# A change to a kernel

A Trainium2 kernel in Tile. Each change is traced through the code before it is run; then its result is given, and at the end why.

## The inputs

From the reference program:

~~~python
D_MODEL = 1024
BATCH = 1
SEQ = 256
DEPTH = 2
HEAD_DIM = 64
N_SB = 6
N_DSA = 6
N_IDX = 8
IDX_DIM = 64
TOPK_MAX = 256
N_HG = 4
HG_DK = 128
HG_DV = 64
D_FF = 4 * D_MODEL
ROPE_THETA = 500000.0
ROT_DIM = HEAD_DIM // 4
Q_BLOCK = 128
HG_CHUNK = 64
EPS = 1e-6
F_MIN = 1e-12
NEG = -1e30
W_SB = N_SB * HEAD_DIM
W_DSA = N_DSA * HEAD_DIM
W_HF = N_HG * HG_DK
W_HV = N_HG * HG_DV
IDX_SCALE = (IDX_DIM * N_IDX) ** -0.5
SPLITS = (W_SB, W_SB, W_SB,
          W_DSA, HEAD_DIM, HEAD_DIM,
          N_IDX * IDX_DIM, IDX_DIM, N_IDX,
          W_HF, W_HF, W_HV, W_HV,
          D_MODEL, D_MODEL, D_MODEL)
D_IN = sum(SPLITS)
DEPTH_2 = 1
MEM_LEN = 256
GRID_W = 64
NA_HEADS = D_MODEL // (2 * HEAD_DIM)
NA_WIN_ROWS = 8
NA_WIN_COLS = 16
DIL_PAIRS = ((128, 1), (512, 4), (2048, 16))
DIL_GROUPS = len(DIL_PAIRS)
DIL_HEADS_PER_GROUP = D_MODEL // (4 * HEAD_DIM)
DIL_HEADS = DIL_GROUPS * DIL_HEADS_PER_GROUP
DIL_BLOCK = 128
MEM_HEADS = 4
T5_BUCKETS = 32
T5_MAX_DIST = 1024
def setup_inputs(seed=0):
    out = dict(first_inputs(seed))
    for name, value in second_inputs(seed + 1).items():
        if name != "x":
            out[name + "_2"] = value
    return out
def setup_inputs(seed=0):
    import zlib
    import numpy as np
    out = dict(_drawn_inputs(seed))
    spreads = {}
    factors = {'norm_mix': 3.234,
     'qn_dsa': 5.829,
     'kn_dsa': 6.961,
     'hgrn_lb': 3.562,
     'hgrn_onorm': 4.469,
     'g_mix_2': 8.0,
     'qk_gain_2': 4.251,
     't5_table_2': 4.041,
     'g_mem_2': 8.0,
     'b_r1_2': 64.0,
     'b_r2_2': 34.768,
     'na_rpb_2': 4.558,
     'g_ffn_2': 8.0}
    for name, (base, spread) in spreads.items():
        noise = np.random.default_rng([zlib.crc32(name.encode()), seed]).standard_normal(out[name].shape)
        drawn = base * np.exp(spread * noise) if base else spread * noise
        out[name] = jnp.asarray(drawn.astype(out[name].dtype))
    for name, factor in factors.items():
        out[name] = (out[name] * factor).astype(out[name].dtype)
    return out
~~~

## The kernel

This version passes the check below. Parts that the changes do not touch are left out, as marked.

~~~python
import math
from contextlib import ExitStack
import numpy as np
import concourse.bass as bass
import concourse.tile as tile
from concourse import mybir
from concourse._compat import with_exitstack
F32 = mybir.dt.float32
F32R = mybir.dt.float32r
BF16 = mybir.dt.bfloat16
U8 = mybir.dt.uint8
U32 = mybir.dt.uint32
# ... lines 13 to 17 left out
T = 256
D = 1024
# ... lines 20 to 26 left out
NE = 32
# ... lines 28 to 40 left out
C_MIX, C_MLP, C_MIX2, C_FFN2, C_MEM, C_LB, C_ON, C_QK, N_COLS = 0, 16, 32, 40, 48, 56, 64, 66, 72
R_QN, R_KN, R_BR, N_ROWS = 0, 128, 256, 292
def _constants():
    i = np.arange(128)
    c = {}
# ... lines 46 to 52 stand in the diff
    for h in LEVELS:
        m = np.zeros((128, 128))
        for p in range(128):
            r = p // (2 * h) * 2 * h + h - 1
            if p > r:
# ... lines 58 to 72 left out
    at, o = {}, 0
    order = [k for k in c if k not in LATE] + list(LATE)
    for k in order:
        at[k] = (o, c[k].shape[1])
        o += c[k].shape[1]
    return at, np.concatenate([np.asarray(c[k], np.float32) for k in order], axis=1)
LATE = ("lev", "sel", "suffix")
CONST_AT, CONSTS = _constants()
N_KEEP = CONST_AT["lev"][0]
class Core:
    def __init__(self, tc, ctx, a, ring=4):
        self.tc, self.nc, self.a, self.ctx = tc, tc.nc, a, ctx
        nc = self.nc
        self.const = ctx.enter_context(tc.tile_pool(name="const", bufs=1))
        self.tiny = ctx.enter_context(tc.tile_pool(name="tiny", bufs=6))
        self.ring = ctx.enter_context(tc.tile_pool(name="ring", bufs=ring))
        self.dram = ctx.enter_context(tc.tile_pool(name="dram", bufs=1, space=bass.MemoryType.DRAM))
# ... lines 90 to 96 stand in the diff
        self.tasks, self.of_table, self.set = [], [], None
    def open_dense(self, low, high):
        pool = lambda ctx, name, bufs, **side: ctx.enter_context(
            self.tc.tile_pool(name=name, bufs=bufs, reuse_waits="tile", **side))
        self.p8 = pool(self.ctx, "p8", 3, side="right")
        self.split_p = pool(low, "split", 4, side="right")
        self.xt = pool(self.ctx, "xt", 1)
        self.p4 = pool(self.ctx, "p4", 8)
        self.p2 = pool(high, "p2", 10)
# ... lines 106 to 112 stand in the diff
    def t4(self, name, dt=F32):
        return self.p4.tile([128, 1024], dt, tag="s4", name=name)
    def t2(self, name, dt=F32):
        return self.p2.tile([128, 512], dt, tag="s2", name=name)
    def load_consts(self):
        nc = self.nc
        x = self.a["x"].rearrange("(t p) d -> p t d", p=128)
        for t in range(2):
            nc.sync.dma_start(self.x[:, t], x[:, t])
        nc.sync.dma_start(self.cst[:, :128], self.a["consts"][:, :128])
# ... lines 123 to 129 stand in the diff
    def step(self):
        for task in list(self.tasks):
            task[2] += task[1]
            while task[2] >= 1:
                task[2] -= 1
# ... lines 135 to 137 left out
    def until(self, reached):
        while not reached():
            assert self.tasks
            self.step()
    def run(self, chunks):
        for _ in self.stream(chunks):
            self.step()
        self.until(lambda: not self.tasks)
    def c(self, name):
        o, n = CONST_AT[name]
        return self.cst[:, o:o + n]
    def ps(self, name="ps"):
        return self.psum.tile([128, 512], F32, tag="ps", name=name)
    def load(self, src, kt, n):
        w = self.ring.tile([128, 2048], F32, tag="w", name="w")
        v = w[:, :kt * n].rearrange("p (k n) -> p k n", n=n)
        if len(src.shape) == 2:
            self.nc.sync.dma_start(v, src.rearrange("(k p) n -> p k n", p=128))
        else:
            for g in range(src.shape[1]):
                m = src.shape[2]
                self.nc.sync.dma_start(v[:, :, g * m:g * m + m], src[:, g].rearrange("(k p) n -> p k n", p=128))
        return v
    def split(self, v):
        nc, k, n = self.nc, v.shape[1], v.shape[2]
# ... lines 163 to 169 left out
    def split_rows(self, v):
        k = v.shape[1]
# ... lines 172 to 184 left out
    def stream(chunks):
        cur = None
        for nxt in chunks:
# ... lines 188 to 193 left out
    def mark(act):
        yield
        act()
    def proj_rows(self, src, n, xs, kt, done, by_tile=False):
# ... lines 198 to 201 left out
        def chunk(k0, k1):
            w, cut = self.split_rows(src() if callable(src) else self.load(src[k0 * 128:k1 * 128], k1 - k0, n))
# ... lines 204 to 219 left out
    def proj_cols(self, src, n, xs, kt, done, early=None):
# ... lines 221 to 227 left out
        def chunk(i):
            blocks = min(per, nb - i)
            v = self.load(src[:, i * 128:(i + blocks) * 128], kt, blocks * 128)
# ... lines 231 to 252 left out
    def rstd(self, out, ms):
        nc = self.nc
        self.tc.keep_in_program_order(nc.gpsimd.tensor_scalar(out, ms, EPS, None, op0=ALU.add))
# ... lines 256 to 263 left out
    def norm(self, gain):
        nc = self.nc
        parts, ready = [], set()
        def task(t):
# ... lines 268 to 272 left out
            ms, rs = self.small(1, "ms"), self.small(1, "rs")
# ... lines 274 to 299 left out
    def late_norm(self, gain, rows=None, parts=None):
        nc = self.nc
        parts, ready = parts or [], []
        rows = rows or [self.x[:, t] for t in range(2)]
# ... lines 304 to 322 left out
        def factor(t, rs=None):
            junk = self.t4("junk")
            ms, rs = self.small(1, "ms"), rs or self.small(1, "rs")
            nc.scalar.activation(junk, rows[t], AF.Square, scale=1.0 / 32, accum_out=ms)
            self.rstd(rs, ms)
            return rs
# ... lines 329 to 331 left out
    def to_parts(self, hi, lo, ps, gain=None):
        if gain is None:
            self.nc.scalar.activation(hi, ps, AF.Copy)
            self.nc.vector.tensor_sub(lo, ps, hi)
        else:
            self.nc.scalar.activation(hi, ps, AF.Identity, scale=gain)
            self.nc.vector.scalar_tensor_tensor(lo, ps, gain, hi, op0=ALU.mult, op1=ALU.subtract)
    def add_x(self, t, c0, ps, factor=None):
        x = self.x[:, t, c0:c0 + ps.shape[1]]
        if factor is None:
            self.nc.vector.tensor_add(x, x, ps)
        else:
            self.nc.vector.scalar_tensor_tensor(x, ps, factor, x, op0=ALU.mult, op1=ALU.add)
    def heads_T(self, out, nb, get, wait=0, order=None, gain=None):
        nc = self.nc
        copy = dict(func=AF.Copy) if gain is None else dict(func=AF.Identity, scale=gain)
        for _ in range(wait):
            yield
        for b0 in range(0, nb, 2):
            m = min(2, nb - b0)
            ps = self.ps().rearrange("p (m t) -> p m t", m=2)
            for b in range(m):
                for t in range(2):
                    ins = nc.tensor.transpose(ps[:, b, t * 128:t * 128 + 128], get(t, b0 + b), self.c("ident"))
                    if b0 == b == t == 0:
                        self.tc.keep_in_program_order(ins)
            for b in range(m):
                o = order and order[b0 + b]
                if o:
                    nc.scalar.activation(out[:, b0 + b].rearrange(o[1], **o[2]), ps[:, b].rearrange(o[0], **o[2]), **copy)
                elif order:
                    nc.scalar.activation(out[:, b0 + b], ps[:, b], **copy)
            if not order:
                nc.scalar.activation(out[:, b0:b0 + m], ps[:, :m], **copy)
            yield
    def softmax(self, lg, raw=None):
        nc, m = self.nc, lg.shape[1]
        mx, sm, rc = self.small(m, "mx"), self.small(m, "sm"), self.small(m, "rc")
        src, scale = (lg, 1.0) if raw is None else (raw, 0.125)
        nc.vector.tensor_reduce(mx, src, axis=AX.X, op=ALU.max, negate=True)
        if raw is not None:
            nc.vector.tensor_scalar(mx, mx, scale, None, op0=ALU.mult)
        for j in range(m):
            self.act(lg[:, j], src[:, j], AF.Exp, bias=mx[:, j:j + 1], scale=scale, accum_out=sm[:, j:j + 1])
        yield
        nc.vector.reciprocal(rc, sm)
        for j in range(m):
            nc.vector.tensor_scalar(lg[:, j], lg[:, j], rc[:, j:j + 1], None, op0=ALU.mult)
        yield
    def table(self, name):
# ... lines 382 to 384 left out
        load = self.nc.scalar.preload_act_table_set if isinstance(name, str) else self.nc.scalar.preload_act_table
        ins = self.tc.keep_in_program_order(load(name))
        for of in self.of_table:
# ... lines 388 to 401 left out
class Memory:
    def __init__(self, core, km, vm):
        self.k, self.nc, self.km, self.vm = core, core.nc, km, vm
    def load(self):
        k, a = self.k, self.k.a
        self.rows = [k.t4("mem") for _ in range(2)]
        for t in range(2):
            self.nc.scalar.dma_start(self.rows[t], a["mem"][t * 128:t * 128 + 128])
    def norm(self):
        k = self.k
        parts = [k.blocks(k.t8(n, F32R).rearrange("p (k t) -> p k t", t=T)) for n in ("memh", "meml")]
        self.xs = k.late_norm(C_MEM, self.rows, parts)
# ... lines 414 to 418 left out
        self.rs = [k.tiny.tile([128, 1], F32, tag="rs_mem", name="rs_mem", bufs=2) for _ in range(2)]
        for t in range(2):
            self.xs.factor(t, self.rs[t])
    def project(self):
        k, nc, a = self.k, self.nc, self.k.a
        raw = {}
        def done(t, ps):
# ... lines 426 to 428 left out
            nc.scalar.activation(x, ps[:, :256], AF.Copy, scale=self.rs[t])
            nc.scalar.activation(sq, x, AF.Square, scale=0.125)
            nc.scalar.activation(self.vm[:, t], ps[:, 256:], AF.Copy, scale=self.rs[t])
            ms, rs = k.small(4, "ms"), k.small(4, "rs")
            nc.vector.tensor_reduce(ms, sq.rearrange("p (h n) -> p h n", n=64), axis=AX.X, op=ALU.add)
            k.rstd(rs, ms)
            xh = x.rearrange("p (h n) -> p h n", n=64)
            nc.vector.tensor_mul(xh, xh, rs[:, :, None].to_broadcast([128, 4, 64]))
            if t:
                k.start(k.heads_T(self.km, 2, lambda t, b: raw["k"][:, 0, t, b * 128:b * 128 + 128], WAIT_X["km"],
                                  gain=k.cols[:, C_QK + 5:C_QK + 6]))
        return k.proj_rows(a["w_mem_kv_2"], 512, lambda t=None, k=8: self.xs(t), 8, done)
class First:
    def __init__(self, core, ctx):
        self.k, self.nc, tc = core, core.nc, core.tc
        self.t8, self.t4, self.t2 = core.t8, core.t4, core.t2
# ... lines 445 to 450 stand in the diff
            for i in range(o, o + n, 512):
                self.raw.append(self.t2("raw")[:, :min(512, o + n - i)])
                self.k.tc.keep_in_program_order(
                    self.nc.gpsimd.dma_start(self.raw[-1], self.k.a["consts"][:, i:i + self.raw[-1].shape[1]]))
    def prepare(self):
        k, nc = self.k, self.nc
        self.lev = self.once.tile([128, 1536], F32R, name="lev")
        self.sel = self.once.tile([128, 192], U8, name="sel")
        self.sums = self.once.tile([128, 2, 128], F32R, name="sums")
# ... lines 460 to 464 left out
        e = self.once.tile([128, 4, 4], F32, name="e_lb")
        self.lb = self.once.tile([128, 2, 4], F32, name="lb")
        self.oml = self.once.tile([128, 2, 4], F32, name="oml")
# ... lines 468 to 478 left out
        nc.vector.tensor_scalar(self.oml, self.lb, -1.0, 1.0, op0=ALU.mult, op1=ALU.add)
    def hgrn_project(self, l, w, xs):
        k, nc = self.k, self.nc
        st = {}
        def tile(name):
            if name not in st:
                st[name] = self.t4(name).rearrange("p (h t) -> p h t", h=4)
            return st[name]
# ... lines 487 to 490 left out
        def f_done(i, ps):
            f = self.t2("sf").rearrange("p (h t) -> p h t", h=2)
            k.sigmoid(f, ps)
            for j in range(2):
                h = i + j
                nc.vector.tensor_scalar(f[:, j], f[:, j], self.oml[:, l, h:h + 1], self.lb[:, l, h:h + 1],
                                        op0=ALU.mult, op1=ALU.add)
            nc.vector.tensor_scalar(tile("hk")[:, i:i + 2], f, -1.0, 1.0, op0=ALU.mult, op1=ALU.add)
# ... lines 499 to 509 left out
        return ([k.mark(lambda: k.table(AF.Sigmoid))] + k.proj_rows(w[:, 3272:3784], 512, xs, 8, v_done)
                + k.proj_cols(w[:, 2760:3272], 512, xs, 8, f_done)
                + k.proj_cols(w[:, 2248:2760], 512, xs, 8, q_done) + [k.mark(begin)])
    def hgrn(self, l, st):
# ... lines 514 to 544 left out
        def scale(t, lev):
# ... lines 546 to 550 left out
            for half, src in ((0, hk), (1, hq)):
                zz = z[:, :, j].rearrange("p h (b u w) -> p h b u w", u=2, w=hw)[:, :, :, half]
                ss = src[:, :, tok].rearrange("p h (b u w) -> p h b u w", u=2, w=hw)[:, :, :, half]
                if half == 0 and lev < 2:
                    k.tc.keep_in_program_order(nc.gpsimd.tensor_mul(zz, zz, ss))
# ... lines 556 to 588 left out
        order = [(t, lev) for t in range(2) for lev in range(8)]
# ... lines 590 to 597 left out
        for i, (t, lev) in enumerate(order):
            ps = products(t, lev)
            if i + 4 < 16:
                nxt = order[i // 4 * 4 + 4]
# ... lines 602 to 608 left out
            if i + 2 < 16:
                scale(*order[i + 2])
# ... lines 611 to 629 left out
        ms, rs = k.small(8, "ms"), k.small(8, "rs")
        nc.vector.tensor_reduce(ms, sq.rearrange("p t h n -> p (t h) n"), axis=AX.X, op=ALU.add)
        k.rstd(rs, ms)
        yield
        og = o.rearrange("p t h n -> p (t h) n")
        nc.vector.tensor_mul(og, og, rs[:, :, None].to_broadcast([128, 8, 64]))
# ... lines 636 to 642 left out
        for m in range(2):
            for t in range(2):
                ins = nc.tensor.transpose(ps[:, m, t * 128:t * 128 + 128], ot[:, t, m * 128:m * 128 + 128], k.c("ident"))
                if m == t == 0:
                    k.tc.keep_in_program_order(ins)
        k.to_parts(hi, lo, ps, k.cols[:, C_ON + l:C_ON + l + 1])
        self.out["hg"] = k.blocks(hi), k.blocks(lo)
    def rope(self, x, n, t):
# ... lines 651 to 655 left out
        wide = lambda v: v[:, None, :].to_broadcast([128, n, v.shape[1]])
# ... lines 657 to 660 left out
    def dsa_project(self, l, w, xs):
        k, nc = self.k, self.nc
        st = {}
        def qk_done(i):
            def done(t, ps):
                if i == 0 and t == 0:
                    st["qk"] = self.t4("qk").rearrange("p (t h n) -> p t h n", t=2, h=8)
                    st["dv"] = self.once.tile([128, 2, 64], F32, name="dv")
# ... lines 669 to 677 left out
                nc.vector.tensor_reduce(st["ms", t][:, h[0]:h[1]], sq, axis=AX.X, op=ALU.add)
                if i:
                    nc.scalar.activation(st["dv"][:, t], ps[:, 192:], AF.Copy)
                    st["rs", t] = k.small(7, "rs")
                    k.rstd(st["rs", t], st["ms", t])
            return done
        def i1_done(t, ps):
            if t == 0:
                st["iqk"] = [self.t4(f"iqk{t}") for t in range(2)]
                st["iw"] = self.once.tile([128, 2, 8], F32, name="iw")
            nc.scalar.activation(st["iqk"][t][:, :292], ps, AF.Copy)
        def i2_done(t, ps):
            x = st["iqk"][t]
            nc.scalar.activation(x[:, 292:576], ps[:, :284], AF.Copy)
            nc.vector.tensor_scalar(st["iw"][:, t], ps[:, 284:292], IDX_SCALE, None, op0=ALU.mult)
# ... lines 693 to 700 left out
    def dsa(self, l, st):
# ... lines 702 to 704 left out
            yield
        iqT = self.once.tile([128, 5, T], F32, name="iqT")
        yield from k.heads_T(iqT, 5, lambda t, b: st["iqk"][t][:, b * 128:b * 128 + 128])
        dqT = self.t4("dqT").rearrange("p (b t) -> p b t", t=T)
        for t in range(2):
# ... lines 710 to 716 stand in the diff
        score = [self.t2("score").rearrange("p (a n) -> p a n", a=2) for _ in range(2)]
        last = None
        def add(j, pss):
            for t, ps in enumerate(pss):
                acc, work = (score[t][:, i, :ps.shape[1]] for i in range(2))
                if j == 0:
                    nc.vector.tensor_scalar(acc, ps, 0.0, iw[:, t, :1], op0=ALU.max, op1=ALU.mult)
                else:
                    nc.scalar.activation(work, ps, AF.Relu)
                    nc.vector.scalar_tensor_tensor(acc, work, iw[:, t, j:j + 1], acc, op0=ALU.mult, op1=ALU.add)
        for j in range(8):
# ... lines 728 to 734 left out
            if last:
                add(*last)
            last = j, pss
            yield
        add(*last)
# ... lines 740 to 751 left out
        for t in range(2):
            acc, work = (score[t][:, i, :128 * t + 128] for i in range(2))
            nc.vector.tensor_scalar(work, acc, GONE, None, op0=ALU.is_equal)
            nc.vector.tensor_scalar(work, work, 1.0, -NEG, op0=ALU.subtract, op1=ALU.mult)
# ... lines 756 to 758 left out
        while "hg" not in self.out:
# ... lines 760 to 762 left out
        for t, pairs in ((0, (0, 1, 2)), (1, (0, 1)), (1, (2,))):
# ... lines 764 to 772 left out
            for odd in range(2):
                lg = self.t2("lg")[:, :m * n].rearrange("p (m n) -> p m n", m=m)
                nc.vector.scalar_tensor_tensor(lg, ps[odd], 0.125, bias[t][:, None, :].to_broadcast([128, m, n]),
                                               op0=ALU.mult, op1=ALU.add)
                lgs.append(lg)
                rest.append(k.softmax(lg))
# ... lines 779 to 841 left out
                nc.vector.tensor_add(zd[:, 0::2], pd[:, 0::2], k.c("sbneg")[:, None, :].to_broadcast([128, 2, 128]))
# ... lines 843 to 875 left out
    def mixer(self, l, xs, then):
# ... lines 877 to 901 left out
                    mix["tiles"] = hi, lo
                hi, lo = (v[i // 4][:, i % 4:i % 4 + 2] for v in mix["tiles"])
# ... lines 904 to 919 left out
        chunks = self.dsa_project(l, w, xs)
# ... lines 921 to 934 left out
    def mlp(self, l, xs, then, by_tile):
        k, nc, a = self.k, self.nc, self.k.a
        acc, square = [], []
        def factors():
            for t in range(2):
                rs = xs.factor(t)
# ... lines 941 to 979 left out
        chunks, downs = [], []
# ... lines 981 to 985 left out
class Second:
    def __init__(self, core, ctx):
        self.k, self.nc, tc = core, core.nc, core.tc
        pool = lambda name, bufs: ctx.enter_context(tc.tile_pool(name=name, bufs=bufs, reuse_waits="tile"))
        self.once = pool("once2", 1)
# ... lines 991 to 1006 left out
    def heads(self, src, n, xs, gain, out, name, by_tile=False, order=None):
# ... lines 1008 to 1010 left out
        def done(t, ps):
# ... lines 1012 to 1019 left out
            ms, rs = k.small(m, "ms"), k.small(m, "rs")
# ... lines 1021 to 1025 left out
        def task():
            for _ in range(WAIT_X[name[:2] + name[2:] * (name[0] == "q" and name[1] == "a")]):
                yield
            yield from k.heads_T(out(), n // 128, lambda t, b: st["x"][t][:, b * 128:b * 128 + 128], order=order,
                                 gain=k.cols[:, C_QK + gain:C_QK + gain + 1])
# ... lines 1031 to 1053 left out
    def pair(self, b, qT, kT, v, logits, out):
# ... lines 1055 to 1061 left out
        for odd in range(2):
            lg = k.t2("lg").rearrange("p (t n) -> p t n", t=2)
# ... lines 1064 to 1084 left out
    def near_pair(self, b, q, kk, v, bias, out):
# ... lines 1086 to 1095 left out
        lg = k.t2("lg").rearrange("p (m n) -> p m n", m=4)
# ... lines 1097 to 1119 left out
    def chunks(self, xs, memory, load_ahead, before_last, then):
# ... lines 1121 to 1124 left out
        def once(name, make):
# ... lines 1126 to 1130 left out
        blocks = lambda name, n: once(name, lambda: k.t4(name)[:, :n * T].rearrange("p (n t) -> p n t", n=n))
        qa, ka = blocks("qa", 4), blocks("ka", 4)
        va = once("va", lambda: [k.t2("va") for _ in range(2)])
        vw = once("vw", lambda: k.t8("vw").rearrange("p (w n) -> p w n", w=4))
        qm = once("qm", lambda: k.t2("qm").rearrange("p (n t) -> p n t", n=2))
        qd = [blocks("qd0", 3), once("qd1", lambda: self.once.tile([128, 3, T], F32, name="qd1"))]
        kd = [blocks("kd0", 3), once("kd1", lambda: self.once.tile([128, 4, T], F32, tag="km", name="kd1")[:, :3])]
        vd = [once(f"vd{b}", lambda: k.t4("vd")[:, :768].rearrange("p (t n) -> p t n", t=2)) for b in range(2)]
        mix = once("mix", lambda: [k.t8("mix", F32R).rearrange("p (s k t) -> p s k t", s=2, t=T) for _ in range(2)])
# ... lines 1140 to 1144 left out
        def na(first):
# ... lines 1146 to 1153 left out
            done.add(f"na{first}")
            if {"na0", "na1"} <= done:
                done.add("na")
                load_ahead(["s8"])
        def mem():
            out = mix()[1]
            yield from self.wait("qm")
            for b in range(2):
                yield from self.pair(b, qm(), self.km, self.vm, lambda h, ps, lg: ps, (out[:, 0, 2 + b], out[:, 1, 2 + b]))
            done.add("mem")
        def dilated(b, t):
# ... lines 1165 to 1180 left out
            for odd in range(2):
                lg = self.lgd.tile([128, 1, 384], F32, tag="lgd", name="lgd")
                nc.vector.scalar_tensor_tensor(lg[:, 0, :T], p[odd][:, :T], 0.125, far[i][:, odd], op0=ALU.mult, op1=ALU.add)
                nc.vector.scalar_tensor_tensor(lg[:, 0, T:].rearrange("p (g n) -> p g n", g=2),
                                               p[odd][:, T:].rearrange("p (g n) -> p g n", g=2), 0.125,
                                               self.far4[:, 2 * b + odd::4], op0=ALU.mult, op1=ALU.add)
                rest.append(k.softmax(lg))
                next(rest[odd])
                lgs.append(lg.rearrange("p m (g n) -> p (m g) n", n=128))
# ... lines 1190 to 1210 left out
            done.add(f"dil{b}{t}")
        def factors():
            self.rs = [self.once.tile([128, 1], F32, name=f"rs_x{t}") for t in range(2)]
            for t in range(2):
                xs.factor(t, self.rs[t])
        def windows(t):
            if t == 0:
                made["rows"] = k.dram.tile([T, 512], F32, name="va_rows")
            rows, pin = made["rows"], k.tc.keep_in_program_order
            pin(nc.gpsimd.dma_start(rows[t * 128:t * 128 + 128], va()[t]))
            if t:
                for i, c in enumerate(WINDOWS):
                    pin(nc.gpsimd.dma_start(vw()[:, i], rows.rearrange("(r c) n -> r c n", r=4)[:, c:c + 32]))
        def rests(b, t):
            v, pin = vd[b](), k.tc.keep_in_program_order
            if t == 0:
                made["rests", b] = k.dram.tile([2, T, 128], F32, name=f"vd_rows{b}")
            rows = made["rests", b]
            pin(nc.gpsimd.dma_start(rows[:, t * 128:t * 128 + 128].rearrange("g p n -> p g n"),
                                    v[:, t, 128:].rearrange("p (g n) -> p g n", g=2)))
            if t:
                for g in range(2):
                    pin(nc.gpsimd.dma_start(v[g * 64:g * 64 + 64, :, 128:], rows[g].rearrange("(j t c) n -> j t (c n)", t=2, c=2)))
        def first_ahead():
            vd[1]()
            k.until(lambda: {"na", "mem"} <= done)
# ... lines 1237 to 1243 stand in the diff
        chunks += self.values(w[:, 1024:1536], 512, xs, lambda t: va()[t], then=windows)
        chunks += self.heads(w[:, 512:1024], 512, xs, 1, ka, "ka") + start(na(0), NA_RATE) + start(na(1), NA_RATE)
        chunks += self.heads(w[:, 3840:4096], 256, xs, 4, qm, "qm") + start(mem(), MEM_RATE)
        for b in range(2):
            cols = lambda o: w[:, o:o + 768].rearrange("r (g b n) -> r g b n", g=3, b=2)[:, :, b]
            chunks += self.heads(cols(1536), 384, xs, 2, qd[b], f"qd{b}", order=[BY_REST] * 3)
            keys = self.heads(cols(2304), 384, xs, 3, kd[b], f"kd{b}", order=[None, BY_REST, BY_REST])
            if b:
                keys.insert(1, k.mark(first_ahead))
            chunks += keys + start(dilated(b, 0), DIL_RATE) + start(dilated(b, 1), DIL_RATE)
            chunks += self.values(cols(3072), 384, xs, lambda t, b=b: vd[b]()[:, t], f"vd{b}", then=lambda t, b=b: rests(b, t))
        def rows(k0):
            return lambda t=None, k=8: [Core.blocks(mix()[k0 // 4][:, i]) for i in range(2)]
        def out():
            k.until(lambda: "na" in done)
            load_ahead(["xh", "xl"])
            w_out[4, 1] = load_out(4, 512)
            load_ahead(["w", "w"])
# ... lines 1262 to 1264 left out
        def load_out(i, j):
            return k.load(a["w_out_2"][i * 128:i * 128 + 512, j:j + 512], 4, 512)
        def load(k0, c):
            if not w_out:
                for i, j in ((0, 0), (0, 512), (4, 0)):
                    w_out[i, j // 512] = load_out(i, j)
            return w_out[k0, c]
        w_out = {}
        for k0 in (0, 4):
            chunks.append(k.mark(last if k0 else out))
            for c in range(2):
                def add(t, ps, c=c, k0=k0):
# ... lines 1277 to 1279 left out
                chunks += k.proj_rows(lambda k0=k0, c=c: load(k0, c), 512, rows(k0), 4, add, by_tile=k0 == 4)
        return chunks
class Experts:
    def __init__(self, core):
        self.k, self.nc = core, core.nc
# ... lines 1285 to 1293 stand in the diff
        k.tc.keep_in_program_order(nc.gpsimd.dma_start(self.w_r, k.a["w_r"].rearrange("(k p) n -> p k n", p=128)))
        for i in range(8):
            nc.gpsimd.tensor_scalar(self.w_r[:, i], self.w_r[:, i], k.cols[:, C_FFN2 + i:C_FFN2 + i + 1], None, op0=ALU.mult)
    def before_last(self, high):
        self.pools["wa"], self.pools["wb"] = (self.pool(high, name, n) for name, n in (("ring_a", 3), ("ring_b", 2)))
        self.tT = self.pools["wa"].tile([128, 2048], F32, tag="wa", name="tT").rearrange("p (k t) -> p k t", t=T)
        self.ms = self.k.tiny.tile([128, 2, 2], F32, tag="ms_x", name="ms_x", bufs=1)
        self.load(["wb", "w", "s4", "s8", "wb", "wa", "wa", "w"])
    def pool(self, ctx, name, bufs):
        side = "right" if ctx is self.low else "left"
        return ctx.enter_context(self.k.tc.tile_pool(name=name, bufs=bufs, reuse_waits="tile", side=side))
    def one(self, shape, name, dt=F32):
        return self.small.tile(shape, dt, name=name)
# ... lines 1307 to 1312 stand in the diff
            e, i = divmod(self.loads, 6)
            views = self.place(self.order[self.loads % len(self.order)], "we")
            self.loads += 1
            w = self.k.a["experts"][e, i].rearrange("p (k n) -> p k n", n=512)
            for j, v in enumerate(views):
                n = v.shape[1]
                w_j, left = w[:, j * n:j * n + n], 6 * NE - self.loads
                if left == 0:
                    cuts = [(v[:, :, c:c + 256], w_j[:, :, c:c + 256]) for c in (0, 256)]
                else:
                    m = 1 if left == 2 else 2 if left in (3, 4, 5) else n
                    cuts = [(v[:, r:r + m], w_j[:, r:r + m]) for r in range(0, n, m)]
                for to, of in cuts:
                    self.k.tc.keep_in_program_order(self.nc.sync.dma_start(to, of))
            self.ready.append([v[:, j] for v in views for j in range(v.shape[1])])
    def piece(self):
        return self.ready.pop(0)
    def start(self, t, c):
        k, x = self.k, self.k.x[:, t, 512 * c:512 * c + 512]
        k.tc.keep_in_program_order(self.nc.scalar.activation(k.ps("junk"), x, AF.Square, scale=1.0 / 32,
                                                             accum_out=self.ms[:, c, t:t + 1]))
        k.start(self.columns(t, c))
    def columns(self, t, c):
        k, nc, pin = self.k, self.nc, self.k.tc.keep_in_program_order
# ... lines 1337 to 1340 left out
        for m in range(4):
            pin(nc.tensor.transpose(ps[:, m], k.x[:, t, (4 * c + m) * 128:(4 * c + m + 1) * 128], k.c("ident")))
        pin(nc.scalar.activation(self.tT[:, 4 * c:4 * c + 4, tok], ps, AF.Copy))
        yield
        if c == 0:
            self.logits[t] = k.ps("lg_ps")[:, :36]
        for m in range(4 * c, 4 * c + 4):
            pin(nc.tensor.matmul(self.logits[t], self.tT[:, m, tok], self.w_r[:, m], start=m == 0, stop=m == 7))
        self.steps += 1
    def route(self):
        k, nc = self.k, self.nc
        v = nc.vector
        wide = lambda ap, n: ap.to_broadcast([128, 2, n])
        k.until(lambda: self.steps == 4)
        self.small = self.pool(self.low, "route3", 1)
        self.lg = self.one([128, 2, 49], "lg")
        self.group, self.best = self.one([128, 2, 8], "group"), self.one([128, 2, 8], "best")
        for b in (self.lg, self.group, self.best):
            nc.gpsimd.memset(b, BIG)
# ... lines 1360 to 1367 stand in the diff
        rs = self.rs = [rs2[:, t:t + 1] for t in range(2)]
# ... lines 1369 to 1375 stand in the diff
            v.match_replace(mg[:, t], group[:, t], lg[:, t, :11], GONE)
        other = self.one([128, 2, 4], "other")
        v.tensor_scalar(other, mg[:, :, 7:], GONE, NEG, op0=ALU.not_equal, op1=ALU.mult)
        f4 = fine.rearrange("p t (g e) -> p t g e", g=4)
        v.tensor_add(f4, f4, other[:, :, :, None].to_broadcast([128, 2, 4, 8]))
        m8, mf = self.one([128, 2, 8], "m8"), self.one([128, 2, 38], "mf")
        for t in range(2):
            v.max(m8[:, t], fine[:, t])
        v.tensor_copy(best[:, :, :2], m8[:, :, :2])
        for t in range(2):
            v.match_replace(mf[:, t], best[:, t], lg[:, t, 11:], GONE)
# ... lines 1387 to 1395 stand in the diff
        self.gathering = self.gather(0)
        self.first = next(self.gathering)
        low = self.one([128, 2, 2], "low")
        v.tensor_scalar(low[:, :, 0], group[:, :, 0], -1.0, None, op0=ALU.mult)
        v.tensor_scalar(low[:, :, 1], m8[:, :, 0], -1.0, None, op0=ALU.mult)
        E, G = self.one([128, 2, NE], "E"), self.one([128, 2, NE], "G")
        gs, den = self.one([128, 2], "gs"), self.one([128, 2], "den")
        for t in range(2):
            k.act(mg[:, t, 7:], lg[:, t, 7:11], AF.Exp, bias=low[:, t, :1], accum_out=gs[:, t:t + 1])
            k.act(E[:, t], fine[:, t], AF.Exp, bias=low[:, t, 1:])
        v.tensor_mul(G, A, E)
        v.tensor_reduce(den, G, axis=AX.X, op=ALU.add)
        v.tensor_mul(den, den, gs)
        v.reciprocal(den, den)
        v.tensor_mul(G, G, wide(den[:, :, None], NE))
        self.G = G
    def gather(self, q):
        k, nc, v = self.k, self.nc, self.nc.vector
        S = self.work.tile([128, 2, 4 * CAP], F32, tag="S", name="S")
        for t in range(2):
            s = S[:, t].rearrange("p (e c) -> p e c", c=CAP)
            v.tensor_tensor(s, k.c("ranks")[:, None, :].to_broadcast([128, 4, CAP]),
                            self.place_of[:, t, 4 * q:4 * q + 4, None].to_broadcast([128, 4, CAP]), op=ALU.is_equal)
            v.tensor_scalar(S[:, t], S[:, t], self.rs[t], None, op0=ALU.mult)
        xs = self.xs_p.tile([128, 8, 4 * CAP], F32, tag="xs", name="xs")
        for k0 in (0, 4):
# ... lines 1422 to 1426 left out
            for i in range(4):
                g = k.cols[:, C_FFN2 + k0 + i:C_FFN2 + k0 + i + 1]
                if i % 2:
                    v.tensor_scalar(xs[:, k0 + i], ps[:, i], g, None, op0=ALU.mult)
# ... lines 1431 to 1433 left out
    def gates(self, S, q):
        k, nc, v = self.k, self.nc, self.nc.vector
        sg = self.work.tile([128, 2, 4 * CAP], F32, tag="sg", name="sg", bufs=1)
        for t in range(2):
            v.scalar_tensor_tensor(sg[:, t].rearrange("p (e c) -> p e c", c=CAP), S[:, t].rearrange("p (e c) -> p e c", c=CAP),
                                   0.0, self.G[:, t, 4 * q:4 * q + 4, None].to_broadcast([128, 4, CAP]),
                                   op0=ALU.is_gt, op1=ALU.mult)
        last = q == NE // 4 - 1
# ... lines 1442 to 1458 left out
    def overflow(self):
# ... lines 1460 to 1466 left out
        top = self.one([128, 1], "top")
        nc.vector.tensor_reduce(top[:1], ps[:1, :128], axis=AX.X, op=ALU.max)
        count = self.one([128, 1], "count", I32)
        nc.vector.tensor_copy(count[:1], top[:1])
# ... lines 1471 to 1477 stand in the diff
        most_tokens = nc.values_load(count[:1], min_val=0, max_val=T)
        with tc.If(most_tokens > LIMIT):
            for t in range(2):
                for c in range(2):
                    for m in range(4):
                        nc.tensor.transpose(ps[:, m * 128:m * 128 + 128], k.x[:, t, (4 * c + m) * 128:(4 * c + m + 1) * 128], k.c("ident"))
                    nc.vector.tensor_copy(tT[:, 4 * c:4 * c + 4, t * 128:t * 128 + 128], ps.rearrange("p (m t) -> p m t", m=4))
            with tc.For_i(0, NE, 1) as e:
                for t in range(2):
                    tok = slice(t * 128, t * 128 + 128)
                    for k0 in (0, 4):
                        for i, w in enumerate((wa, wb)):
                            nc.sync.dma_start(w, piece(e, 2 * i + k0 // 4))
                            for kk in range(4):
                                gain = k.cols[:, C_FFN2 + k0 + kk:C_FFN2 + k0 + kk + 1]
                                nc.vector.tensor_scalar(w[:, kk], w[:, kk], gain, None, op0=ALU.mult)
                                nc.tensor.matmul(hs[i], tT[:, k0 + kk, tok], w[:, kk], start=k0 + kk == 0, stop=k0 + kk == 7)
                    nc.scalar.activation(g, hs[0], AF.Silu, scale=self.rs[t])
                    nc.vector.scalar_tensor_tensor(g, hs[1], self.rs[t], g, op0=ALU.mult, op1=ALU.mult)
# ... lines 1497 to 1499 left out
                    for c, w in enumerate((wa, wb)):
# ... lines 1501 to 1504 left out
                        nc.vector.scalar_tensor_tensor(x, yp, late[:, t, bass.ds(e, 1)], x, op0=ALU.mult, op1=ALU.add)
    def run(self, out):
# ... lines 1507 to 1509 left out
        y4, nxt = None, self.first
        for e in range(NE):
# ... lines 1512 to 1515 left out
            if i in (1, 2) and e + 4 < NE:
# ... lines 1517 to 1519 left out
            last = e == NE - 1
# ... lines 1521 to 1537 left out
            else:
                nc.vector.scalar_tensor_tensor(g, g, gate[:, i:i + 1], hp[:, 1], op0=ALU.mult, op1=ALU.mult)
# ... lines 1540 to 1543 left out
            if i == 0 and gate is None:
                y4 = [self.y_p.tile([128, D], F32, tag="y4", name="y4")]
            def copy_y(yp, js, cs):
                ys = [v[i * 32:i * 32 + 32].rearrange("p (c j n) -> p c j n", c=2, j=4) for v in y4]
# ... lines 1548 to 1555 left out
            def sum_up(c):
                for t in range(2):
                    for n, v in enumerate(y4):
                        ins = nc.tensor.matmul(acc[t][c], sgT[:, t * 128:t * 128 + 128], v[:, c * 512:c * 512 + 512],
                                               start=e == 3, stop=last and n == 1)
                        if last:
                            k.tc.keep_in_program_order(ins)
# ... lines 1563 to 1577 left out
                        copy_y(yp[:, None], js, slice(c, c + 1))
                for c in range(2):
                    sum_up(c)
            else:
                yp = k.ps("yp")[:, :256].rearrange("p (c n) -> p c n", c=2)
# ... lines 1583 to 1590 stand in the diff
                for c in range(2):
                    sum_up(c)
def _biases(rpb, t5):
    out = np.full((9, 128, 512), NEG, np.float32)
    col = np.arange(64)
# ... lines 1596 to 1598 left out
    at = np.clip(keys - col[:, None] + 15, 0, 30)
# ... lines 1600 to 1620 left out
def _prepare(i):
# ... lines 1622 to 1627 left out
    a["rows"] = np.concatenate(
# ... lines 1629 to 1635 left out
    pieces = np.empty((NE, 6, 128, 4, 512), np.float32)
    for j, n in enumerate(("w1_2", "w3_2")):
        pieces[:, 2 * j:2 * j + 2] = f(n)[0].reshape(NE, 2, 4, 128, 512).transpose(0, 1, 3, 2, 4)
    pieces[:, 4:] = f("w2_2")[0].reshape(NE, 4, 128, 2, 512).transpose(0, 3, 2, 1, 4)
    a["experts"] = pieces.reshape(NE, 6, 128, 2048)
# ... lines 1641 to 1644 left out
def tile_kernel(ctx: ExitStack, tc: tile.TileContext, a, out):
    core = Core(tc, ctx, a)
    core.load_consts()
    low, high, part = ExitStack(), ExitStack(), ExitStack()
    core.open_dense(low, high)
# ... lines 1650 to 1662 left out
    def chunks():
# ... lines 1664 to 1666 left out
        for layer in range(2):
            yield from first.mixer(layer, norms[2 * layer], norms[2 * layer + 1])
            if layer:
                yield core.mark(second_block)
            mlp = first.mlp(layer, norms[2 * layer + 1], norms[2 * layer + 2], not layer)
            if layer:
                mlp.insert(M_AT[2], core.mark(lambda: experts.load_router(low)))
                mlp.insert(M_AT[1], core.mark(lambda: memory[0].norm()))
                mlp.insert(M_AT[0], core.mark(lambda: memory[0].load()))
            yield from mlp
        yield from second[0].chunks(norms[4], memory[0].project(), experts.load, moe, experts.start)
    core.run(chunks())
    low.close()
    experts.route()
    experts.run(out)
    high.close()
    low.close()
def kernel(**inputs):
# ... lines 1685 to 1691 stand in the diff
        tile_kernel(tc, aps, out)
    r = bass_utils.run_bass_kernel_spmd(nc, [arrays], core_ids=[0])
    return r.results[0]["out"].reshape(1, T, D)
~~~

## The check

Each version is built for the chip and then run in the instruction-level simulator with its race detector on. The run must end, and the outputs must be finite and agree with the reference within bounds. A version can fail by a data race, a semaphore race, a deadlock, NaN or inf, wrong values, a read of memory that it has not written, or a refusal by the build. The simulator fills memory that was never written with NaN and refuses most reads of bytes that still belong to an earlier tile. Tile gives a tile its slot at its first write; tiles of one tag take their slots in the order in which the code first writes them, while other ready work may be reordered; a deadlock over slots is found when the kernel is built.

## Change 1, to the kernel above

~~~diff
--- before.py
+++ after.py
@@ -46,7 +46,6 @@
     c["ident"] = np.eye(128)
     c["suffix"] = i[:, None] >= i[None, :]
     c["ones"] = np.ones((128, 128))
-    c["before"] = i[:, None] < i[None, :]
     c["sbneg"] = np.where(i[:, None] < i[None, :], 0.0, NEG)
     c["causneg"] = np.where(i[None, :] <= i[:, None], 0.0, NEG)
     mats, sels = [], []
@@ -90,7 +89,7 @@
         self.psum = ctx.enter_context(tc.tile_pool(name="psum", bufs=8, space=PSUM))
         self.cst = self.const.tile([128, N_KEEP], F32, name="cst")
         self.cols = self.const.tile([128, N_COLS], F32, name="cols")
-        self.rows = self.const.tile([128, N_ROWS], F32, name="rows")
+        self.rows = self.const.tile([128, N_ROWS - R_BR], F32, name="rows")
         self.half = self.const.tile([128, 16], F32, name="half")
         nc.gpsimd.memset(self.half, -0.5)
         self.x = self.const.tile([128, 2, D], F32, name="x")
@@ -106,7 +105,7 @@
         self.new_pool = pool
     def open_extra(self, high):
         high.close()
-        self.extra = self.new_pool(self.ctx, "extra", 1)
+        self.extra = self.new_pool(self.ctx, "extra", 2)
         self.p2 = self.new_pool(high, "p2", 10)
     def t8(self, name, dt=F32):
         return self.p8.tile([128, 2048], dt, tag="s8", name=name)
@@ -123,7 +122,7 @@
         nc.sync.dma_start(self.cols, self.a["cols"])
     def load_later(self):
         nc, pin = self.nc, self.tc.keep_in_program_order
-        pin(nc.gpsimd.dma_start(self.rows, self.a["rows"].to_broadcast([128, N_ROWS])))
+        pin(nc.gpsimd.dma_start(self.rows, self.a["rows"][:, R_BR:].to_broadcast([128, N_ROWS - R_BR])))
         pin(nc.gpsimd.dma_start(self.cst[:, 128:], self.a["consts"][:, 128:N_KEEP]))
     def start(self, gen, rate=1):
         self.tasks.append([gen, rate, 0])
@@ -445,6 +444,8 @@
         self.once = ctx.enter_context(tc.tile_pool(name="once", bufs=1))
         self.oT = ctx.enter_context(tc.tile_pool(name="oT", bufs=1))
     def load(self):
+        self.gains = self.once.tile([128, R_BR], F32, name="gains")
+        self.k.tc.keep_in_program_order(self.nc.gpsimd.dma_start(self.gains, self.k.a["rows"][:, :R_BR].to_broadcast([128, R_BR])))
         self.raw = []
         for name in ("lev", "sel", "suffix"):
             o, n = CONST_AT[name]
@@ -710,7 +711,7 @@
             x = qk[:, t, :7]
             k.tc.keep_in_program_order(nc.vector.tensor_mul(x, x, st["rs", t][:, :, None].to_broadcast([128, 7, 64])))
             for h0, h1, r in ((0, 6, R_QN), (6, 7, R_KN)):
-                gain = k.rows[:, r + l * 64:r + l * 64 + 64]
+                gain = self.gains[:, r + l * 64:r + l * 64 + 64]
                 nc.vector.tensor_mul(x[:, h0:h1], x[:, h0:h1], gain[:, None, :].to_broadcast([128, h1 - h0, 64]))
             self.rope(x, 7, t)
             nc.gpsimd.tensor_copy(qk[:, t, 7], qk[:, t, 6])
@@ -1237,7 +1238,7 @@
             load_ahead(["s4", "s4", "s4"])
         start = lambda gen, rate=1: [k.mark(lambda: k.start(gen, rate))]
         chunks = [k.mark(factors)] + list(memory)
-        chunks.insert(1, k.mark(lambda: load_ahead(["extra"])))
+        chunks.insert(1, k.mark(lambda: load_ahead(["extra", "extra"])))
         for i in range(2):
             chunks += self.heads(w[:, i * 256:i * 256 + 256], 256, xs, 0, lambda i=i: qa()[:, 2 * i:2 * i + 2], f"qa{i}", by_tile=i == 0,
                                  order=[BY_WINDOW] * 2)
@@ -1285,9 +1286,11 @@
         self.order = []
         self.pools = {"xh": core.xt, "xl": core.xt, "s4": core.p4, "s8": core.p8, "w": core.ring}
         self.loads, self.ready, self.turn = 0, [], 0
-        self.logits, self.steps = {}, 0
+        self.logits, self.steps, self.spares = {}, 0, 0
     def load_router(self, low):
         k, nc = self.k, self.nc
+        self.before = k.c("sbneg")
+        k.tc.keep_in_program_order(nc.gpsimd.tensor_scalar(self.before, self.before, 0.0, None, op0=ALU.is_equal))
         self.low = low
         self.pools["extra"] = k.extra
         self.w_r = self.pool(low, "router", 1).tile([128, 8, 36], F32, name="w_r")
@@ -1307,6 +1310,12 @@
     def place(self, tag, name, dt=F32):
         n = 2 if tag == "s4" else 1
         return [self.pools[tag].tile([128, 2048 // n], dt, tag=tag, name=name).rearrange("p (k n) -> p k n", n=512) for _ in range(n)]
+    def spare(self, name, dt=F32):
+        self.spares = max(self.spares, 6 * NE)
+        while self.order[self.spares % len(self.order)] == "s4":
+            self.spares += 1
+        self.spares += 1
+        return self.place(self.order[(self.spares - 1) % len(self.order)], name, dt)[0]
     def load(self, places=()):
         self.order += places
         while len(self.ready) < len(self.order) and self.loads < 6 * NE:
@@ -1360,8 +1369,8 @@
         self.xs_p = self.pool(self.low, "xs3", 2)
         self.y_p = self.pool(self.low, "y3", 1)
         self.work = self.pool(self.low, "work3", 2)
-        self.pools["wc"] = self.pool(self.low, "ring_c", 2)
-        self.load(["s8", "wa", "wc", "wc"])
+        self.pools["wc"] = self.pool(self.low, "ring_c", 3)
+        self.load(["s8", "wa", "wc", "wc", "wc"])
         rs2 = self.one([128, 2], "rs")
         v.tensor_add(rs2, self.ms[:, 0], self.ms[:, 1])
         k.rstd(rs2, rs2)
@@ -1369,7 +1378,7 @@
         lg, group, best = self.lg, self.group, self.best
         fine = lg[:, :, 11:43]
         for t in range(2):
-            v.scalar_tensor_tensor(lg[:, t, 7:43], self.logits[t], rs[t], k.rows[:, R_BR:R_BR + 36], op0=ALU.mult, op1=ALU.add)
+            v.scalar_tensor_tensor(lg[:, t, 7:43], self.logits[t], rs[t], k.rows, op0=ALU.mult, op1=ALU.add)
         v.tensor_reduce(group[:, :, 0], lg[:, :, 7:11], axis=AX.X, op=ALU.max)
         mg = self.one([128, 2, 11], "mg")
         for t in range(2):
@@ -1387,9 +1396,9 @@
         A = self.one([128, 2, NE], "A")
         v.tensor_scalar(A, mf[:, :, :NE], GONE, None, op0=ALU.is_equal)
         pp = [k.ps()[:, :NE] for _ in range(2)]
-        nc.tensor.matmul(pp[0], k.c("before"), A[:, 0], start=True, stop=True)
+        nc.tensor.matmul(pp[0], self.before, A[:, 0], start=True, stop=True)
         nc.tensor.matmul(pp[1], k.c("ones"), A[:, 0], start=True, stop=False)
-        nc.tensor.matmul(pp[1], k.c("before"), A[:, 1], start=False, stop=True)
+        nc.tensor.matmul(pp[1], self.before, A[:, 1], start=False, stop=True)
         place = self.place_of = self.one([128, 2, NE], "place")
         for t in range(2):
             v.scalar_tensor_tensor(place[:, t], pp[t], 1.0, A[:, t], op0=ALU.add, op1=ALU.mult)
@@ -1471,7 +1480,7 @@
         late = self.one([128, 2, NE], "late")
         nc.vector.tensor_scalar(late, self.place_of, float(LIMIT), None, op0=ALU.is_gt)
         nc.vector.tensor_mul(late, late, self.G)
-        (wa,), (wb,), (tT,) = (self.place(tag, n) for tag, n in (("wa", "wa"), ("s8", "wb"), ("wa", "tT")))
+        wa, wb, tT = (self.spare(n) for n in ("wa", "wb", "tT"))
         tT = tT.rearrange("p k n -> p (k n)").rearrange("p (k t) -> p k t", t=T)
         ga = self.y_p.tile([128, D], F32, tag="y4", name="ga")
         g, gT = ga[:, :512], ga[:, 512:]
@@ -1583,8 +1592,8 @@
                 for c in range(2):
                     products(self.piece(), yp[:, c], range(4))
                 if gate is not None and i == 0:
-                    y4 = [v[:, n:n + 2].rearrange("p k n -> p (k n)")
-                          for v in self.place(self.order[6 * NE % len(self.order)], "y4", F32R) for n in range(0, v.shape[1], 2)]
+                    y4 = self.spare("y4", F32R)
+                    y4 = [y4[:, n:n + 2].rearrange("p k n -> p (k n)") for n in (0, 2)]
                 copy_y(yp, range(4), slice(0, 2))
             self.load()
             if i == 3 and not last:
@@ -1685,7 +1694,7 @@
     import concourse.bacc as bacc
     from concourse import bass_utils
     arrays = _prepare(inputs)
-    nc = bacc.Bacc("TRN2", target_bir_lowering=False, num_devices=1)
+    nc = bacc.Bacc("TRN2", target_bir_lowering=False, num_devices=1, dynamic_dma_scratch_size=2048)
     aps = {n: nc.dram_tensor(n, v.shape, mybir.dt.from_np(v.dtype), kind="ExternalInput").ap() for n, v in arrays.items()}
     out = nc.dram_tensor("out", (T, D), F32, kind="ExternalOutput").ap()
     with tile.TileContext(nc) as tc:
~~~

### Trace

1. Hunks in order.
   - `_constants`: `before` goes, so `N_KEEP` falls by 128 columns (512 B per partition).
   - `rows`: 292 to 36 columns. Its DMA in `load_later` reads `[:, R_BR:]`.
   - `extra`: 1 to 2 buffers of 8192 B. `load_ahead(["extra", "extra"])` gives it two order entries.
   - `First.load`: new `gains`, [128, 256] in `once`, read in `dsa`.
   - `load_router`: `sbneg` is turned in place into `self.before`, used by two matmuls in `route`.
   - `spare`: new chooser of slots for `wa`, `wb`, `tT` and the last `y4`.
   - `ring_c`: 2 to 3 buffers, with a third `wc` entry.
   - `Bacc`: `dynamic_dma_scratch_size=2048`.

2. Does the in-place conversion give the same matrix? The old constant was `i[:, None] < i[None, :]`. `sbneg` is `np.where(i[:, None] < i[None, :], 0.0, NEG)`. `is_equal` with 0.0 gives 1 exactly where p < column, and 0 where the value is -1e30. As stationary operand it sums A over k < m, as before. GpSimd reads and writes SBUF only, on the same partitions, so its lack of PSUM access does not matter. Values agree.

3. Can any use of `sbneg` follow the overwrite? The printed reader is `nc.vector.tensor_add(zd[:, 0::2], pd[:, 0::2], k.c("sbneg")...)` in `First`, which runs once per layer. `load_router` is inserted only `if layer:` into the MLP of layer 1, and `yield from first.mixer(...)` has handed over all the mixer chunks before that. The mixer's output projection consumes the attention results, so the readers are traced first, and Tile adds the write-after-read wait. `M_AT` and the mixer's closing wait are left out. The later matmul in `route` reads bytes written under the same `cst` tile, so Tile orders it. The dataflow supports this order.

4. The `rows` split. 292 − 256 = 36. `lg[:, t, 7:43]` is 36 wide, and `k.rows` is now exactly [128, 36]. `R_QN + l*64 + 64` is at most 128 and `R_KN + 64 + 64` is 256, so every index into `gains` is below 256. The source must be [1, 292], since the earlier `to_broadcast([128, N_ROWS])` widens a dimension of 1; column slices of it are legal. The writer of `gains` is the pinned DMA at the head of `First.load`, and the reader is `self.gains` in `First.dsa`, the same object. `load` also brings in `lev` and `sel`; its call line is left out. Closed on the names and bounds.

5. The rotation of expert loads. The printed calls give this order: 0–1 extra, 2 s8, 3–5 s4, 6 xh, 7 xl, 8–9 w, 10 wb, 11 w, 12 s4, 13 s8, 14 wb, 15–16 wa, 17 w, 18 s8, 19 wa, 20–22 wc.
   - Length 23.
   - Entries against slots: extra 2/2, s8 3/3, s4 4 entries of two tiles against 8, xh and xl one each, w 4/4, wb 2/2, wa 3/3, wc 3/3. `tT` of the router takes a `wa` slot; its last use is in `columns`, whose four steps `k.until(lambda: self.steps == 4)` awaits before the third `wa` load is traced.
   - Every pool is filled exactly, so no hidden load call is needed for the count.
   - First trip: load 0 to extra. Middle: load 23 to extra again, reusing piece 0's slot, freed at e = 0. Last: load 191 at 191 mod 23 = 7, xl.
   While the list grows, `loads` equals the old length, so `order[loads % len]` picks the new entries one by one.

6. Does `extra` exist before its two loads? `self.pools["extra"] = k.extra` is set in `load_router`, inside layer 1, and the loads come in `Second.chunks` afterwards. `open_extra` closes `high`, opens `extra`, then reopens `p2`, so stack order is kept.

7. `spare` by hand. `max(0, 192)` is 192, and 192 mod 23 = 8: w. The next ones are 193 → 9: w, 194 → 10: wb, 195 → 11: w. Position 12 (s4) is not reached, so the skip never acts. With the old length 21 the start was 192 mod 21 = 3, an s4, which explains the old two-tile loop over `self.place(...)`; the new single tile of four 512 rows gives two [128, 1024] views for n in (0, 2), the two that `sum_up` expects.

8. Can a spare wait for a slot that frees too late? Spares 192–195 replace pieces 169–172. Expert 28 owns pieces 168–173, and `y4` is chosen when `gate is not None and i == 0`, after expert 28's pieces have been popped. By then the loads are finished: 174 consumed plus 23 exceeds 192. So `y4` needs no later consumer. The line that calls `overflow` is left out. Its old tiles came from wa, s8, wa. With 21 entries, the wa positions 14 and 15 held pieces 182 and 183, of expert 30. A call that could obtain those slots without waiting on later code can obtain slots from pieces 169–172 too. If `overflow` comes before `y4` takes its spare, the four are merely dealt in another order, still from expert 28. No slot cycle follows.

9. Shapes of spares: `place` returns [128, 4, 512] for w and wb. `wa[:, kk]`, and the flattening of `tT` to 8 × 256, fit. The comprehension reads `y4` before it is rebound. F32R is 4 bytes, the same slot size.

10. Space. Kept constants fall by 512 + 1024 = 1536 B; the scratch falls by 16384 − 2048 = 14336 B. In `First`, `gains` adds 1024 B, so that phase shrinks. In `Second`, `extra` adds 8192 B against 15872 B freed. In `route`, extra and wc add 16384 B against 15872 B freed: a net growth of 512 B. Known large pools there: x 8192, ring 32768, xt 16384, p4 32768, p8 24576, extra 16384, wa 24576, wb 16384, wc 24576, in all 196608 of 229376 − 2048 = 227328. The small tiles, `CAP` and several `work` tiles are left out, so the total cannot be formed. The 512 B stays as a risk.

11. Does the smaller scratch hold the Pool queue's descriptors? The Trainium skill's DMA page puts SWDGE rings in this SBUF carveout, 16 B per descriptor, with each ring on 16 partitions; its hang page names too many descriptors for the carveout as a hang. 2048/16 is 128 entries per partition. Largest printed Pool DMA: `w_r`, 128 × 8 runs of 144 B, 1024 over 16 engines = 64, plus one for completion: 65. `rests` writes 256 runs: 17 per engine. `gains`, `rows` and the constant pieces are 128 runs: 9. Each fits in 128. The skill does not say how a nearly full ring is paced. Expert pieces go by `nc.sync`, which uses no ring there. No overflow is shown for any single transfer.

12. Weighing. The riskiest new access is the overwrite of `sbneg`, closed by `if layer:` placing it after the second mixer. Spare slots close on pieces 169–172. Left over are 512 B in the routing phase and the 2048 B ring; neither is shown to break. The forecast is a pass, with a build refusal for space the likeliest alternative.

Verdict before the run: it passes the check (chance of passing: 82 in 100).

### Result

The version passed the check. It also gave the right result on a Trainium2 chip.

## Why change 1 passed

A near version deadlocked:

~~~text
DeadlockException: Deadlock detected!
Tile tT_16134 (needed by I-16150, BassTileConditionalBlock from kernel.py::1479) is waiting for a slot of tag 'wa' of pool 'ring_a' (bufs=3); only 2 of that tag's slots are held (by we_15873, y4_15862), but this control-flow block can't start until as many are free as its body uses.
If the tiles on a line above must be live at the same time, raise bufs= for their tag or give some of them another tag.
  line 1691, in kernel: with tile.TileContext(nc) as tc:
~~~

From that version to this one (the hunks that bear on the fault; 9 others are left out):

~~~diff
--- before.py
+++ after.py
@@ -1308,4 +1311,10 @@
         n = 2 if tag == "s4" else 1
         return [self.pools[tag].tile([128, 2048 // n], dt, tag=tag, name=name).rearrange("p (k n) -> p k n", n=512) for _ in range(n)]
+    def spare(self, name, dt=F32):
+        self.spares = max(self.spares, 6 * NE)
+        while self.order[self.spares % len(self.order)] == "s4":
+            self.spares += 1
+        self.spares += 1
+        return self.place(self.order[(self.spares - 1) % len(self.order)], name, dt)[0]
     def load(self, places=()):
         self.order += places
@@ -1361,6 +1370,6 @@
         self.y_p = self.pool(self.low, "y3", 1)
         self.work = self.pool(self.low, "work3", 2)
-        self.pools["wc"] = self.pool(self.low, "ring_c", 2)
-        self.load(["s8", "wa", "wc", "wc"])
+        self.pools["wc"] = self.pool(self.low, "ring_c", 3)
+        self.load(["s8", "wa", "wc", "wc", "wc"])
         rs2 = self.one([128, 2], "rs")
         v.tensor_add(rs2, self.ms[:, 0], self.ms[:, 1])
@@ -1472,5 +1481,5 @@
         nc.vector.tensor_scalar(late, self.place_of, float(LIMIT), None, op0=ALU.is_gt)
         nc.vector.tensor_mul(late, late, self.G)
-        (wa,), (wb,), (tT,) = (self.place(tag, n) for tag, n in (("wa", "wa"), ("s8", "wb"), ("wa", "tT")))
+        wa, wb, tT = (self.spare(n) for n in ("wa", "wb", "tT"))
         tT = tT.rearrange("p k n -> p (k n)").rearrange("p (k t) -> p k t", t=T)
         ga = self.y_p.tile([128, D], F32, tag="y4", name="ga")
@@ -1584,6 +1593,6 @@
                     products(self.piece(), yp[:, c], range(4))
                 if gate is not None and i == 0:
-                    y4 = [v[:, n:n + 2].rearrange("p k n -> p (k n)")
-                          for v in self.place(self.order[6 * NE % len(self.order)], "y4", F32R) for n in range(0, v.shape[1], 2)]
+                    y4 = self.spare("y4", F32R)
+                    y4 = [y4[:, n:n + 2].rearrange("p k n -> p (k n)") for n in (0, 2)]
                 copy_y(yp, range(4), slice(0, 2))
             self.load()
~~~

The easiest place to break is the choice of slots for the tiles made at the tail of the expert loads. The near version has 22 order entries, two of them `extra` and two `wc`: its `extra` lines are not printed, but the message finds `y4` in `ring_a`, and with a single `extra` the length would be 21 and `y4` would sit in an `s4`. There 192 mod 22 = 16 is a `wa` entry, so `y4` took a slot of `ring_a`. Load 191 falls on 191 mod 22 = 15, also `wa`. The message names just these as holders, likely load 191 for `we_15873`, with `y4_15862`. The block in `overflow` takes two `wa` slots, for `wa` and `tT`, and `bufs=3` leaves one free.

The rule is the message's: the block "can't start until as many are free as its body uses". The holders' readers are likely after the block; the call of `overflow` is left out.

Now a third `wc` makes the length 23, and `self.spares += 1` gives each spare the next entry: positions 8 to 11, that is w, w, wb, w, after pieces 169 to 172, all of expert 28. With `y4` first, the block needs two w and one wb. Once expert 28's pieces are read, at most `y4` and piece 178 hold any of the four w slots, and at most piece 175 one of the two wb slots. The build finds enough.

The kernel before the change also took `wa` twice, but its length 21 put `y4` on 192 mod 21 = 3, an `s4`.

The trace in hindsight. Step 8 decided it: four spares behind pieces 169 to 172 of expert 28. One false statement there: "By then the loads are finished". By the printed calls, 168 + 23 = 191 loads were issued when `y4` is chosen; load 191 follows in that iteration's `self.load()`. It goes to position 7, xl, so the finding stands. Step 8 also did not state the message's rule on the slots a block needs before it can start, and rested on the left-out call of `overflow`. Steps 3 and 4 rested on left-out lines for the order of `sbneg` and the call of `load`. The result settles those, the 512 B of step 10, and the 2048 ring of step 11 for this kernel, on the chip too.

To carry over. When a change alters the length of a rotating list of slots, recompute which tags the tail tiles get, and check that a conditional block finds all the slots that the tiles first written in its body take free at once, beside holders read later.
